# A change to a kernel

A Trainium2 kernel in Tile. Each change is traced through the code before it is run; then its result is given, and at the end why.

## The inputs

From the reference program:

~~~python
D_MODEL = 1024
BATCH = 1
SEQ = 512
DEPTH = 1
EPS = 1e-6
POOL_WINDOWS = (2, 4, 8, 16)
POOL_GROUPS = 4
POOL_WIDTH = D_MODEL // 2
POOL_GROUP_DIM = POOL_WIDTH // POOL_GROUPS
DN_HEADS = 8
DN_HEAD_DIM = 128
DN_WIDTH = DN_HEADS * DN_HEAD_DIM
CONV_WIDTH = 4
CHUNK = 64
PEER_HEADS = 8
N_KEYS = 128
N_EXPERTS = N_KEYS * N_KEYS
PEER_TOPK = 16
PEER_HALF = 128
PEER_QUERY_DIM = 2 * PEER_HALF
PEER_BLOCK = 64
SPLIT_POINTS = (
    POOL_WIDTH,
    POOL_WIDTH + 3 * DN_WIDTH,
    POOL_WIDTH + 4 * DN_WIDTH,
    POOL_WIDTH + 4 * DN_WIDTH + DN_HEADS,
    POOL_WIDTH + 4 * DN_WIDTH + 2 * DN_HEADS,
    POOL_WIDTH + 4 * DN_WIDTH + 2 * DN_HEADS + D_MODEL,
)
IN_COLS = POOL_WIDTH + 4 * DN_WIDTH + 2 * DN_HEADS + 2 * D_MODEL
SSD_HEADS = 16
SSD_HEAD_DIM = 64
SSD_INNER = SSD_HEADS * SSD_HEAD_DIM
SSD_GROUPS = 2
SSD_STATE = 128
SSD_CONV = 4
SSD_SCAN_CHUNK = CHUNK
CONV_DIM = SSD_INNER + 2 * SSD_GROUPS * SSD_STATE
SB_HEADS = 16
SB_HEAD_DIM = 64
SB_BLOCK = 128
def setup_inputs(seed=0):
    out = dict(first_inputs(seed))
    for name, value in second_inputs(seed + 1).items():
        if name != "x":
            out[name + "_2"] = value
    return out
def setup_inputs(seed=0):
    import zlib
    import numpy as np
    out = dict(_drawn_inputs(seed))
    spreads = {}
    factors = {'b_gate_2': 8.0, 'conv_b_2': 3.309}
    for name, (base, spread) in spreads.items():
        noise = np.random.default_rng([zlib.crc32(name.encode()), seed]).standard_normal(out[name].shape)
        drawn = base * np.exp(spread * noise) if base else spread * noise
        out[name] = __import__('jax').numpy.asarray(drawn.astype(out[name].dtype))
    for name, factor in factors.items():
        out[name] = (out[name] * factor).astype(out[name].dtype)
    return out
~~~

## The kernel

This version passes the check below. Parts that the changes do not touch are left out, as marked.

~~~python
from collections import deque
from contextlib import ExitStack
from itertools import zip_longest
import numpy as np
import concourse.bass as bass
import concourse.tile as tile
from concourse import mybir
F32 = mybir.dt.float32
F32R = mybir.dt.float32r
F16 = mybir.dt.float16
BF = mybir.dt.bfloat16
I32 = mybir.dt.int32
U32 = mybir.dt.uint32
AF = mybir.ActivationFunctionType
OP = mybir.AluOpType
# ... lines 16 to 20 left out
S, D = 512, 1024
NT = 4
# ... lines 23 to 32 left out
class Engine:
    def __init__(self, k, i, eng, per_elem):
        self.k, self.i, self.eng, self.per_elem, self.last = k, i, eng, per_elem, []
    def __getattr__(self, name):
        f = getattr(self.eng, name)
# ... lines 38 to 55 left out
                    outs.append(ap.name)
            cost = 0.07 + 0.065 * ("accum_out" in kw) + chained + n * self.per_elem
            self.last = outs
            k.done[self.i] = end = max(k.done[self.i], k.t, start) + cost
            for name in outs:
                k.ready[name] = self.i, end + 0.1
            return f(*args, **kw)
        return call
class Core:
    def __init__(self, k, nc):
        self.nc = nc
        self.vector, self.scalar = Engine(k, 0, nc.vector, 0.00106), Engine(k, 1, nc.scalar, 0.0009)
    def __getattr__(self, name):
        return getattr(self.nc, name)
class K:
    def __init__(self, tc, ctx, a, plan=None):
        self.tc, self.ctx, self.a = tc, ctx, a
        self.done, self.ready, self.counting, self.forced = [0.0, 0.0], {}, True, False
        self.nc = Core(self, tc.nc)
        self.n = 0
        self.plan, self.rec, self.late_low = plan, [], None
# ... lines 77 to 83 stand in the diff
        self.n += 1
        return f"{s}_{self.n}"
    def dump(self, name, ap):
        if name in self.a:
            self.nc.sync.dma_start(out=self.a[name], in_=ap)
    def spawn(self, gen, delay=0.0, slack=1.5):
        task = [gen, self.t + delay, slack]
        self.bg.append(task)
        return task
    def when(self, t):
        while self.t < t and not self.forced:
            yield t - self.t
    def dve(self, lat=0.2):
        return self.when(self.done[0] + lat)
    def act(self, lat=0.2):
        return self.when(self.done[1] + lat)
    def step(self, task):
        try:
            d = next(task[0])
# ... lines 103 to 115 left out
    def drain(self, task):
        nested, self.nest = self.nest, True
        forced, self.forced = self.forced, self.forced or nested
        while task in self.bg:
            if task[1] > self.t and not nested:
                self.t = task[1]
                for o in list(self.bg):
                    if o is not task:
                        while o[1] <= self.t and self.step(o):
                            pass
            if task in self.bg:
                self.step(task)
        self.nest, self.forced = nested, forced
# ... lines 129 to 132 left out
    def mm(self, ps, l, r, **kw):
        n = 1
        for d in r.shape[1:]:
            n *= d
        self.nc.tensor.matmul(ps, l, r, **kw)
        self.t += max(n, 64) * (4 if r.dtype == F32 else 1) / 2400
        self.ready[ps.name] = None, self.t + 0.2
    def tr(self, ps, src, ident):
        self.nc.tensor.transpose(ps, src, ident)
        self.t += 0.11
        self.ready[ps.name] = None, self.t + 0.2
    @staticmethod
    def all(steps):
        for _ in steps:
            pass
    def rsqrt(self, pool, out, v, tag):
        self.all(self.rsqrt_steps(pool, out, v, tag))
# ... lines 150 to 169 left out
    def root_table(self):
        self.nc.scalar.preload_act_table_set("sqrt_and_others")
    def normed(self, v, pairs, two):
# ... lines 173 to 177 left out
        for k, (dst, src) in enumerate(pairs):
            if two and k % 2:
                self.nc.scalar.activation(dst, src, AF.Copy, scale=rs[:, k:k + 1])
# ... lines 181 to 188 left out
    def split(self, src, hi, lo, scale=None):
        nc = self.nc
        if scale is None:
            nc.scalar.copy(hi, src)
            nc.vector.tensor_tensor(lo, src, hi.bitcast(F32), OP.subtract)
        else:
            nc.scalar.activation(hi, src, AF.Copy if isinstance(scale, float) else AF.Identity, scale=scale)
            nc.vector.scalar_tensor_tensor(out=lo, in0=src, scalar=scale, in1=hi.bitcast(F32),
                                           op0=OP.mult, op1=OP.subtract)
    def fetch(self, i):
        if self.plan is None or i in self.fetched or i >= len(self.plan) or not self.raws:
            return
        name, idx = self.plan[i]
# ... lines 202 to 207 left out
    def part(self, i):
        if i in self.parted:
            return
        self.parted.add(i)
        if self.plan is not None:
            if i < len(self.plan):
                self.emit_part(i)
            return
        self.done[1] = max(self.done[1], self.t) + 0.07 + 1024 * self.nc.scalar.per_elem
        if self.l_dve(i):
            self.done[0] = max(self.done[0], self.t, self.done[1] + 0.1) + 0.07 + 1024 * self.nc.vector.per_elem
    def emit_part(self, i):
# ... lines 220 to 227 left out
        eng = self.nc.vector if self.l_dve(i) else self.nc.gpsimd
        low = lambda: eng.tensor_tensor(l, raw, h.bitcast(F32), OP.subtract)
        low() if self.late_low is None else self.late_low.append(low)
        self.parts[i] = (h, l)
        self.fetched[i] = None
        if self.more or any(raw is r for r in self.raw2):
            self.raws.append(raw)
    def ahead(self, part=True):
        if part:
            self.part(self.cur + 1)
        if self.plan is not None:
            for k in range(self.cur + 2, self.cur + 8):
                self.fetch(k)
    def slab(self, name, *idx):
        i = self.cur
        self.cur += 1
        self.rec.append((name, idx))
        assert self.plan is None or self.plan[i] == (name, idx)
        self.part(i)
        if self.plan is None:
            self.plan, self.counting = self.rec, False
            self.emit_part(i)
            self.plan, self.counting = None, True
        h, l = self.parts.pop(i)
        src = self.a[name][idx]
        if len(src.shape) == 3:
            c = src.shape[1]
            return h.rearrange("p (c w) -> p c w", c=c), l.rearrange("p (c w) -> p c w", c=c)
        return h, l
    def mm3(self, ps, terms, mid=None):
        n = 3 * len(terms)
        i = 0
        for (lh, ll, rh, rl) in terms:
            for l, r in ((lh, rh), (lh, rl), (ll, rh)):
                self.mm(ps, l, r, start=(i == 0), stop=(i == n - 1))
                i += 1
            if i % 6 == 0:
                self.pump()
            if mid and i == n // 2:
                mid()
    def proj_feat(self, name, idxs, act, consume, bufs=2, mid=None):
        ah, al = act
        chunk = lambda x, c: x[c] if isinstance(x, list) else x[:, c, :]
        j = 0
        idxs = list(idxs)
        if self.pending:
            (feat, halves, lag, tag), self.pending = self.pending, None
            first, idxs, j = idxs[:2], idxs[2:], 2
            hl = [self.slab(name, first[0])]
            pss = [self.pmm.tile([128, 512], F32, name=self.nm("pf"), tag=tag[0], bufs=tag[1]) for _ in first]
            lag = (2, lag)
            tok = lambda x, half: x.rearrange("p (n t) -> p n t", n=NT)[:, half[0]:half[1] + 1:half[1] - half[0], :]
            for s in range(16 + lag[1]):
                if s == max(lag[1] - 4, 1):
                    hl.append(self.slab(name, first[1]))
                    self.cur -= 1
                if s == 10 and self.spare:
                    self.part(self.cur + 1)
                if s == 8:
                    self.all(self.prep.pop(0))
                if s < 16:
                    feat(s % 8, halves[s // 8])
                for jj in range(2):
                    k = s - lag[jj]
                    if 0 <= k < 16:
                        h, l = hl[jj]
                        c, half = k % 8, halves[k // 8]
                        for n, (x, y) in enumerate(((l, ah), (h, al), (h, ah))):
                            self.mm(tok(pss[jj], half), x[:, c, :], tok(y[:, c, :], half), start=(k == 0 and n == 0),
                                    stop=(k == 15 and n == 2), skip_group_check=True)
                    if k == 15:
                        self.ahead()
                        self.cur += 1 - jj
                        consume(jj, pss[jj])
                if s and self.prep and next(self.prep[0], self) is self:
                    self.prep.pop(0) if s > 8 else None
            while self.prep:
                self.all(self.prep.pop(0))
# ... lines 306 to 316 left out
    def proj_tok(self, name, i, act, consume, tag=("mm", 2), last=False):
# ... lines 318 to 325 left out
        for hf, t in order:
            if hf not in hl:
                hl[hf] = self.slab(name, i, hf)
                if last and hf:
                    self.cur -= 1
            h, l = hl[hf]
            sl = slice(t * 128, t * 128 + 128)
            for c in range(4):
                lh, ll = ah[:, 4 * hf + c, sl], al[:, 4 * hf + c, sl]
                for n, (x, y) in enumerate(((ll, h), (lh, l), (lh, h))):
                    self.mm(pst[t // per][:, t % per, :], x, y[:, c, :],
                            start=(hf == 0 and c == 0 and n == 0 and t % per == 0),
                            stop=(hf == 1 and c == 3 and n == 2 and t % per == per - 1),
                            skip_group_check=True)
            self.pump()
            if t == NT - 1:
                self.ahead(not last or hf == 0)
                if last and hf == 0:
                    self.cur += 1
            if hf == 1 and t % per == per - 1:
                consume(t + 1 - per, pst[t // per])
    def proj_wide(self, name, i, act, consume, last=False):
# ... lines 348 to 353 left out
        for q, t in order:
            if q not in hl:
                hl[q] = self.slab(name, i, q)
                if last and q == 3:
                    self.cur -= 1
# ... lines 359 to 365 left out
            if t == NT - 1:
                self.ahead(not last or q < 3)
                if last and q == 2:
                    self.cur += 1
            if q == 3:
                consume(t, pst[t])
    def feat(self, src, dh, dl, scale, pool=None):
        def chunk(c, tiles=range(NT)):
            ps = (pool or self.pmm).tile([128, 512], F32, name=self.nm("tp"), tag="tp", bufs=2)
            for t in tiles:
                self.tr(ps[:, t * 128:(t + 1) * 128], src[:, t, c * 128:(c + 1) * 128], self.ident)
            step = tiles[1] - tiles[0]
            ts = lambda x: x.rearrange("p (n t) -> p n t", n=NT)[:, tiles[0]:tiles[-1] + 1:step, :]
            self.split(ts(ps), ts(dh[:, c, :]), ts(dl[:, c, :]), scale(c))
        return chunk
    def silu2(self, dst, ps):
        self.nc.scalar.activation(dst, ps, AF.Tanh, scale=0.5)
        self.nc.vector.scalar_tensor_tensor(out=dst, in0=dst, scalar=1.0, in1=ps, op0=OP.add, op1=OP.mult)
    def softplus(self, pool, out, x, tag):
# ... lines 385 to 395 left out
        nc.scalar.activation(e, ab, AF.Exp, scale=-1.0)
# ... lines 397 to 406 left out
    def consts(self):
        nc, a = self.nc, self.a
        self.ctx.enter_context(self.tc.manual_schedule())
        cp = self.ctx.enter_context(self.tc.tile_pool(name="consts", bufs=1))
        self.cp = cp
        self.ident = cp.tile([128, 128], F32, name="ident")
# ... lines 413 to 418 left out
        self.big = self.ctx.enter_context(self.tc.tile_pool(name="big", bufs=1))
    def more_consts(self):
# ... lines 421 to 432 left out
        nc.vector.tensor_copy(self.identb, self.ident)
        yield
        self.pick = cp.tile([128, 16], F32R, name="pick")
        nc.vector.tensor_tensor(self.pick, self.ident[:, 0:16], self.ident[:, 32:48], OP.add)
        self.fold = cp.tile([128, 16], F32, name="fold")
        nc.vector.tensor_tensor(self.fold, self.ident[:, 0:16], self.ident[:, 16:32], OP.add)
# ... lines 439 to 448 left out
    def block1_(self):
        nc, a, tc = self.nc, self.a, self.tc
        vec = self.vec
        with ExitStack() as ctx:
# ... lines 453 to 461 left out
            def norm(t0):
                for t in (t0, t0 + 1):
                    nc.sync.dma_start(out=x_t[:, t, :], in_=a["x"][t * 128:(t + 1) * 128, :])
                    if t == 0:
                        nc.sync.dma_start(out=self.ident, in_=a["c_ident"])
# ... lines 467 to 482 left out
            self.root_table()
            first, second = norm(0), norm(2)
            next(first)
            nc.sync.dma_start(out=self.vec, in_=a["vec"])
            self.fetch(0)
            next(second)
            self.fetch(1)
            next(first)
            self.late_low = []
            self.part(0)
            self.prep = [second, self.more_consts(), narrow_cols()]
            self.all(first)
            for low in self.late_low:
                low()
            self.late_low = None
# ... lines 498 to 519 left out
            def gate_b(i):
# ... lines 521 to 526 left out
                def put_g(j, ps):
                    nc.scalar.activation(sg, ps, AF.Tanh, scale=0.5)
# ... lines 529 to 532 left out
            self.drain(bg0)
# ... lines 534 to 543 left out
            self.drain(bg1)
# ... lines 545 to 563 left out
            def put_h(i):
                def f(t, ps):
# ... lines 566 to 571 left out
                    if i == 1 and t % 2:
                        pairs = [(hn[:, k, :], h_out[:, k, :]) for k in (t - 1, t)]
                        self.prep = [self.normed(self.mean_eps(ss[:, t - 1:t + 1]), pairs, t == 1)]
                        if t == 1:
                            for _ in range(2):
                                next(self.prep[0])
                    elif i == 1 and t == 2:
                        self.part(self.cur + 1)
                        self.all(self.prep[0])
                return f
            self.root_table()
# ... lines 583 to 586 left out
    def narrow(self, xn, whl, out, bufs):
        xnh, xnl = xn
        ps = self.pmm.tile([128, 512], F32, name=self.nm("pn"), tag="sc", bufs=bufs)
        for c in range(8):
            self.mm(ps[0:32], whl[:, c, :], xnh[:, c, :], start=(c == 0), stop=False, skip_group_check=True)
            self.mm(ps[0:16], whl[:, c, 0:16], xnl[:, c, :], start=False, stop=(c == 7), skip_group_check=True)
# ... lines 593 to 597 left out
    def decay_rates(self, pba, narrow):
# ... lines 599 to 602 left out
        nc.scalar.activation(beta, pba[:, :, 0:8], AF.Exp, scale=-1.0)
# ... lines 604 to 624 left out
        nc.scalar.activation(ng, pg[:, 0, :], AF.Copy, scale=-1.0)
# ... lines 626 to 637 left out
    def conv(self, f, ps, base, nf, out, bias=None):
        nc, vec = self.nc, self.vec
        self.convs = [task for task in self.convs if task in self.bg]
        while len(self.convs) > (1 if len(out.shape) == 2 else 3):
            self.drain(self.convs.pop(0))
        cw = lambda j: vec[:, base + j * nf + f:base + j * nf + f + 1]
        y = self.wk.tile([128, 512], F32, name=self.nm("cy"), tag="cy", bufs=5)
        nc.scalar.activation(y, ps, AF.Identity, scale=cw(3), **({} if bias is None else dict(bias=bias)))
# ... lines 646 to 651 left out
        def silu():
            yield from self.dve(0.1)
            nc.scalar.activation(out, y, AF.Tanh, scale=0.5)
# ... lines 655 to 658 left out
    def pool_in(self, xn):
        nc, a, vec = self.nc, self.a, self.vec
        wk = self.wk
# ... lines 662 to 665 left out
        def pool(gi, xa):
# ... lines 667 to 680 left out
            nc.vector.scalar_tensor_tensor(out=p[:, 16:], in0=s[:, 32:], scalar=1.0 / win, in1=xa[:, 32:],
                                           op0=OP.mult, op1=OP.subtract)
            inv = self.row[:, R_INV + 16 * gi:R_INV + 16 * gi + 16]
            nc.vector.tensor_tensor(p[:, :16], s[:, 16:32], inv, OP.mult)
            nc.vector.tensor_tensor(p[:, :16], p[:, :16], xa[:, 16:32], OP.subtract)
            yield from self.dve(0.3)
            py = self.pmm.tile([128, 512], F32, name=self.nm("py"), tag="tp", bufs=2)
# ... lines 688 to 695 left out
    def pool_up(self, xn, merged, blocks):
        nc, wk = self.nc, self.wk
        yh, yl = self.yhl
        for i in blocks:
            sg = wk.tile([128, 528], F32, name=self.nm("sga"), tag="sg", bufs=4)[:, :512]
            def put_g(j, ps, sg=sg):
                nc.scalar.activation(sg, ps, AF.Tanh, scale=0.5)
# ... lines 703 to 706 left out
            if self.pool_last in self.bg:
                self.drain(self.pool_last)
# ... lines 709 to 727 left out
    def delta_qk(self, gi, g, xn, first, bg):
        nc, wk, sm, dn = self.nc, self.wk, self.sm, self.dn
# ... lines 730 to 733 left out
        def late(hh, j, silu):
            yield from silu
            pk = self.pmm.tile([128, NT, 128], F32, name=self.nm("pk"), tag="tp", bufs=2)
            for n in range(NT):
                self.tr(pk[:, n, :], qk[:, hh, n, j, :], self.ident)
# ... lines 739 to 744 left out
        def norms():
            while len(tasks) < 2 * HG or not self.forced and any(task in self.bg for task in tasks):
                yield 0.4
            for task in tasks:
                if task in self.bg:
                    self.drain(task)
# ... lines 751 to 774 left out
    def delta_v(self, gi, g, xn):
        nc, wk = self.nc, self.wk
        h0 = 4 * gi
        vs = g["vs"]
        def late(hh, vt, silu):
# ... lines 780 to 783 left out
            for n in range(NT):
                self.tr(pv[:, n, :], vt[:, n * 128:(n + 1) * 128], self.ident)
# ... lines 786 to 788 left out
        def putv(hh, ps):
            vt = wk.tile([128, 512], F32, name=self.nm("vt"), tag="cy", bufs=5)
            self.convs.append(self.spawn(late(hh, vt, self.conv(16 + h0 + hh, ps, V_CW, 24, vt))))
        self.proj_feat("w_in_t", range(20 + h0, 24 + h0), xn, putv)
    def delta_bg(self, gi, g, zs):
        nc, wk, sm, dn = self.nc, self.wk, self.sm, self.dn
# ... lines 795 to 833 left out
        W = wk.tile([128, 32, 32], F32, name=self.nm("W"), tag="W")
# ... lines 835 to 844 left out
        for m in range(31):
# ... lines 846 to 850 left out
            nc.vector.tensor_tensor(V[:, :nj, m + 1:], V[:, :nj, m + 1:], tmp, OP.subtract)
# ... lines 852 to 885 left out
        nc.scalar.activation(Uu[0:32, :, 32:64], pz[0:32], AF.Copy, scale=-1.0)
        nc.scalar.activation(Uu[64:96, :, 96:128], pz2[64:96], AF.Copy, scale=-1.0)
# ... lines 888 to 890 left out
        for u8 in range(2):
            us = slice(8 * u8, 8 * u8 + 8)
            pt = self.pmm.tile([64, 8, 64], F32, name=self.nm("pt64"), tag="sc", bufs=4)
            for u in range(8):
                self.tr(pt[:, u, :], Uu[0:64, 8 * u8 + u, 0:64], self.ident[0:64, 0:64])
# ... lines 896 to 908 left out
        for u8 in range(2):
# ... lines 910 to 916 left out
            nc.scalar.activation(Uu[0:64, us, 64:128], pz, AF.Copy, scale=-1.0)
# ... lines 918 to 991 left out
        for hh in range(HG):
            yield from self.when(made[hh])
            ps = self.pmm.tile([128, 512], F32, name=self.nm("tpo"), tag="sc", bufs=4)
            for t in range(NT):
                self.tr(ps[:, t * 128:(t + 1) * 128], vs[:, t, hh, :], self.ident)
# ... lines 997 to 1002 left out
    def peer_(self):
# ... lines 1004 to 1007 left out
        with ExitStack() as ctx:
# ... lines 1009 to 1017 left out
            wf = big.tile([128, D], F32, name="wf", tag="A")
            nc.sync.dma_start(out=wf, in_=a["brow"][:, B_FFN:B_FFN + D].to_broadcast([128, D]))
# ... lines 1020 to 1040 left out
            qs, made, gather = [], [], []
# ... lines 1042 to 1048 left out
            def selects():
                ready = deque()
                for hh in range(H1):
# ... lines 1052 to 1058 left out
                    for t in range(NT):
# ... lines 1060 to 1063 left out
                        if t == 0 and hh % 4 == 3:
                            yield from self.route(0, slice(hh - 3, hh + 1))
                            if hh == 3:
                                gather.append(self.spawn(self.gather(hn), slack=30.0))
                        if t == 2 and len(made) >= 2 * hh + 4 and made[2 * hh + 3] <= self.t:
                            ready.append(scores(hh + 1))
            def put_q(j, ps):
                if j == 0:
                    nc.vector.tensor_tensor(hn[:, 0, :], hn[:, 0, :], wf, OP.mult)
# ... lines 1073 to 1082 left out
            self.l_dve = lambda i: False
            sel = self.spawn(selects())
            self.proj_feat("w_q_t", range(16), (hnh, hnl), put_q)
            def chain():
                while sel in self.bg:
                    yield 1.0
                self.l_dve = lambda i: True
# ... lines 1090 to 1112 left out
            self.drain(routing)
# ... lines 1114 to 1123 left out
            def weigh(act, g):
                b4 = lambda t_: t_.rearrange("p n (b t) -> p b n t", t=32)
                w = wk.tile([128, 2, ND], F32, name=self.nm("wr"), tag="pr", bufs=1)
                whl = wk.tile([128, 2, 2, ND], F32R, name=self.nm("whl"), tag="st", bufs=2)
                nc.vector.tensor_tensor(b4(w), b4(act), g, OP.mult)
                nc.scalar.copy(whl[:, 0], w)
                nc.vector.tensor_tensor(whl[:, 1], w, whl[:, 0].bitcast(F32), OP.subtract)
                return [(whl[:, 0, k], whl[:, 1, k]) for k in range(2)]
            self.nup = 0
            def up(*items, then=None):
                hl = [self.slab("up_t", i) for i, _ in items]
                n = len(items)
                for t in range(3):
                    sl = slice(t * 128, t * 128 + 128)
                    for j, (_, (wh, wl)) in enumerate(items):
                        uh, ul = hl[j]
                        for k, (l, r) in enumerate(((wh, uh), (wh, ul), (wl, uh))):
                            for f in range(2):
                                self.mm(ys[t][:, f, :], l[:, sl], r[:, f * 512:(f + 1) * 512],
# ... lines 1143 to 1149 stand in the diff
                if self.nup == NE - 11:
                    self.more = False
                    self.raws = deque(r for r in self.raws if any(r is b for b in self.raw2))
                self.ahead()
                if self.nup == NE - 3:
# ... lines 1155 to 1161 stand in the diff
                if n0 < NE:
                    stage(load)
                else:
                    load()
                ib += 1
            ctx2.close()
            py = ctx.enter_context(tc.tile_pool(name="pps2", bufs=1, space=PSUM))
            ys = [py.tile([128, 2, 512], F32, name=f"y{t}") for t in range(1, NT)]
            self.pace = (NE * 18 * 512 / 2400 - self.pace2) / (256 - self.ngather)
            def pair(i):
                r = weigh(ar[:, (i // 4) % 2, i % 4:i % 4 + 2, :], gr[:, (i // 4) % 2, :, i % 4:i % 4 + 2, :])
# ... lines 1173 to 1179 stand in the diff
                up(two[0])
                if i == NE - 4:
# ... lines 1182 to 1203 stand in the diff
    def top16(self, *rows):
        nc = self.nc
        for src, tmp, vo, io in rows:
            nc.vector.max(out=vo[:, 0:8], in_=src)
        for src, tmp, vo, io in rows:
            nc.vector.max_index(out=io[:, 0:8], in_max=vo[:, 0:8], in_values=src)
        for src, tmp, vo, io in rows:
            nc.vector.match_replace(out=tmp, in_to_replace=vo[:, 0:8], in_values=src, imm_value=-3e38)
        for src, tmp, vo, io in rows:
            nc.vector.max(out=vo[:, 8:16], in_=tmp)
        for src, tmp, vo, io in rows:
            nc.vector.max_index(out=io[:, 8:16], in_max=vo[:, 8:16], in_values=tmp)
    def route(self, t, hs=slice(0, H1)):
        nc, wk = self.nc, self.wk
        W = lambda n, shp, dt=F32, b=1: wk.tile(shp, dt, name=self.nm(n), tag=n, bufs=b)
        nh = hs.stop - hs.start
# ... lines 1220 to 1232 left out
        nc.vector.tensor_tensor(flat(dz), flat(z)[:, :, 2:34], flat(z)[:, :, 0:32], OP.subtract)
# ... lines 1234 to 1246 left out
        nc.vector.tensor_tensor(gate, tv, tv[:, :, 0:1].to_broadcast(s8), OP.subtract)
# ... lines 1248 to 1289 left out
    def gates(self, t, Gd):
        nc, wk = self.nc, self.wk
        i12, gate = self.eidg
        W = lambda n, shp, dt=F32, b=1: wk.tile(shp, dt, name=self.nm(n), tag=n, bufs=b)
        yield from self.dve()
        ps = self.ptp.tile([128, 4, 128], F32, name=self.nm("pt3"), tag="tp", bufs=2)
        self.tr(ps[:, 0, :], i12[:, 0], self.ident)
        self.tr(ps[:, 1, :], i12[:, 1], self.ident)
        self.tr(ps[:, 2, :], gate.rearrange("p h k -> p (h k)"), self.ident)
        TI, TG = (W(n, [128, 64, 2, 2], F16) for n in ("TI", "TG"))
        part = lambda t_: t_.rearrange("p k (a b) -> p k a b", b=2)
        nc.scalar.copy(TI.rearrange("p a k b -> p k a b"), part(ps[:, 0:2]))
        hi, lo = TG[:, :, 0], TG[:, :, 1]
        g = ps[:, 2].rearrange("p (a b) -> p a b", b=2)
        nc.scalar.activation(hi, g, AF.Copy, scale=GS)
        yield 2.0
        nc.vector.scalar_tensor_tensor(out=lo, in0=g, scalar=GS, in1=hi, op0=OP.mult, op1=OP.subtract)
        def finish(b, s, stg, oh, o1):
            ps = self.ptp.tile([128, 8, 128], F32, name=self.nm("pg8"), tag="gb", bufs=2)
            for q in range(8):
                for k in range(2):
                    self.mm(ps[:, q], oh[:, q // 2, 1, q % 2::2], o1[:, q // 2, k, q % 2::2], start=(k == 0), stop=(k == 1))
            nc.scalar.activation(stg[:, :, 8 * s:8 * s + 8].rearrange("p i t -> p t i"), ps, AF.Copy, scale=1 / GS)
# ... lines 1313 to 1317 left out
        for b in range(4):
            stg = self.big.tile([128, 128, 32], F32, name=self.nm("stg"), tag="DH"[b % 2])
            for s in range(4):
                x, begin = 16 * b + 4 * s, self.t
                col = lambda t_: t_[:, x:x + 4].rearrange("p a k b -> p (a k) b")[:, :, None, :].to_broadcast(shp)
                oh = W("oh0", [128, 4, 2, 128], F32, 2).bitcast(F16)
                o1 = W("o12", [128, 4, 2, 128], F32, 2).bitcast(F16)
                flat = lambda t_: t_.rearrange("p a k (i b) -> p (a k) i b", b=2)
                nc.vector.tensor_tensor(flat(oh), iota, col(TI), OP.is_equal)
                nc.vector.tensor_tensor(flat(o1), oh[:, :, 0:1].to_broadcast([128, 4, 2, 256]), col(TG), OP.mult)
                yield from self.dve()
                finish(b, s, stg, oh, o1)
                yield from self.when(begin + self.gpace)
    def gather(self, hn):
        nc, a, wk = self.nc, self.a, self.wk
# ... lines 1333 to 1357 left out
        for n, (kind, s) in enumerate(items):
# ... lines 1359 to 1371 left out
            yield self.pace
# ... lines 1373 to 1380 left out
    def decay_rows(self, gr, gw, nh, bufs):
        nc = self.nc
        ps = self.pmm.tile([128, 512], F32, name=self.nm("pgr"), tag="sc", bufs=bufs)
# ... lines 1384 to 1386 left out
        nc.vector.tensor_tensor(gr[32:32 + nh], ps[32:32 + nh], gr[32:32 + nh].bitcast(F32), OP.subtract)
    def decay(self, pd, gr, nh, col, nb, out):
        nc = self.nc
        self.mm(pd, self.identb, self.mnegb[:, None, :].to_broadcast([128, NT, 128]),
                start=True, stop=False, skip_group_check=True)
        self.mm(pd, self.pick[:, col:col + 1].to_broadcast([128, 128]),
                gr.rearrange("p (n i) -> p n i", n=NT), start=False, stop=True, skip_group_check=True)
# ... lines 1394 to 1398 left out
    def block2_(self):
# ... lines 1400 to 1402 left out
        TK = lambda n, tag, dt=F32: big.tile([128, NT, D], dt, name=n, tag=tag)
        with ExitStack() as ctx:
# ... lines 1405 to 1408 left out
            xn = x2h, x2l = B8("x2h", "F", F32R), B8("x2l", "G", F32R)
            self.pending = self.feat(self.xs, x2h, x2l, lambda c: vec[:, V_NPRE + c:V_NPRE + c + 1]), ((1, 2), (0, 3)), 6, ("sc", 2)
            self.x2 = self.h
            self.spawn(self.block_input())
            self.wdt = wk.tile([128, 8, 32], F32R, name="ws2hl", tag="wshl")
            self.bc = wk.tile([128, 4, 512], F32, name="bc", tag="bc")
            self.bt = wk.tile([128, 2, NT, 128], F32, name="bt", tag="bt")
            third = big.tile([128, 2, 1024], F32R, name="third", tag="C")
            self.spare = third[:, 0], third[:, 1]
            zt, yt, vt, og = TK("zt", "A"), TK("yt", "B"), TK("v2t", "H"), B8("og", "D")
            late = None
            def turn(src, dst, copy, silu):
                yield from silu
                pt = self.pmm.tile([128, NT, 128], F32, name=self.nm("ptb"), tag="tp", bufs=2)
                for n in range(NT):
                    self.tr(pt[:, n, :], src[:, n * 128:(n + 1) * 128], self.ident)
# ... lines 1425 to 1430 stand in the diff
                    silu = turn(self.bc[:, j, :], self.bt[:, j], nc.scalar.copy, silu)
                self.convs.append(self.spawn(silu))
            self.proj_feat("w_in2_t", range(8, 12), xn, put_bc)
            self.scan_rates(xn)
            xt = TK("xt", "C")
            def put_xs(f, ps):
                nonlocal late
                y = wk.tile([128, 512], F32, name=self.nm("xsf"), tag="cy", bufs=5)
                silu = self.conv(f, ps, V_CW2, 12, y, bias=vec[:, V_CB2 + f:V_CB2 + f + 1])
                late = self.spawn(turn(y, xt[:, :, f * 128:(f + 1) * 128], nc.vector.tensor_copy, silu))
                self.convs.append(late)
            self.proj_feat("w_in2_t", range(0, 8), xn, put_xs)
            scan = self.spawn(self.scan(xt, yt, late))
            for i in range(4):
                self.proj_tok("w_z2_t", i, xn,
                              lambda t, ps, i=i: self.silu2(zt[:, t:t + 2, i * 256:i * 256 + 256], ps),
                              tag=("mm" if i else "sd", 2))
            for i in range(4):
                self.proj_tok("w_v2_t", i, xn,
                              lambda t, ps, i=i: nc.scalar.copy(vt[:, t:t + 2, i * 256:i * 256 + 256], ps))
            yf = {}
            norm = self.spawn(self.scan_norm(scan, yt, zt, yf, B8))
            self.proj_feat("w_in2_t", range(28, 36), xn, lambda j, ps: self.silu2(og[:, j, :], ps))
            sgs = [self.gate2(xn, 36 + i, i) for i in range(4)]
            self.drain(norm)
# ... lines 1456 to 1460 left out
                               nc.vector.scalar_tensor_tensor(out=merged[:, i, :], in0=sgs[i], scalar=1.0, in1=ps,
                                                              op0=OP.add, op1=OP.mult))
            self.dump("d_m1", merged)
        with ExitStack() as ctx:
            wk = self.wk = ctx.enter_context(tc.tile_pool(name="bwk", bufs=1))
            self.pmm = ctx.enter_context(tc.tile_pool(name="bps", bufs=1, space=PSUM))
            oh, ol = B8("oh2", "C", F32R), B8("ol2", "A", F32R)
            self.trilr = wk.tile([128, 128], F32R, name="trilr")
            nc.vector.scalar_tensor_tensor(out=self.trilr, in0=self.triu, scalar=-1.0, in1=self.ones, op0=OP.add,
                                           op1=OP.mult)
            nc.vector.tensor_tensor(self.trilr, self.trilr.bitcast(F32), self.ident, OP.subtract)
            self.nonesr = wk.tile([128, 128], F32R, name="nonesr")
            nc.vector.tensor_scalar(self.nonesr, self.ones, -1.0, None, op0=OP.mult)
            nc.scalar.preload_act_table_set("natural_log_exp_and_others")
            self.qk = {}
            lanes = [self.stick(s_, vt, og, oh, ol) for s_ in range(2)]
# ... lines 1477 to 1483 stand in the diff
                    T = lambda n, b=1: wk.tile([128, 512], F32R, name=self.nm(n), tag=f"{n}{which}", bufs=b)
                    hl, lo = (T("qa"), T("qb", 2 - which)), klow if which else [T("ql")] * 2
                    half = (slice(0, 64), slice(64, 128))
                    for s_ in range(2):
                        nc.scalar.activation(hl[s_][half[s_]], ps[half[s_]], AF.Copy, scale=scale)
                        if which:
                            nc.scalar.dma_start(out=hl[s_][half[1 - s_]].bitcast(F32), in_=hl[s_][half[s_]].bitcast(F32))
                    def rest():
                        for s_ in range(2):
                            nc.vector.scalar_tensor_tensor(out=lo[s_][half[s_]], in0=ps[half[s_]], scalar=scale,
                                                           in1=hl[s_][half[s_]].bitcast(F32), op0=OP.mult, op1=OP.subtract)
                        if not which:
                            for s_ in range(2):
                                nc.sync.dma_start(out=hl[s_][half[1 - s_]].bitcast(F32), in_=lo[s_][half[s_]].bitcast(F32))
                    self.rest = rest
                    self.qk[f, which] = hl, lo
# ... lines 1500 to 1510 left out
            for f in range(9):
                def mid0():
                    if f < 8:
                        go(0)
                    if f:
                        go(1)
                    if f < 8:
                        go(0)
                def mid1():
                    go(1)
                    go(0)
                    go(1)
                if f:
                    go(0)
                    if f < 8:
                        self.rest()
                filler(f + 1, 0, mid0)
                if f:
                    go(1)
                if f < 7:
                    self.rest()
                if f < 8:
                    filler(f + 1, 1, mid1)
            NG = 4
            for sg in sgs:
                nc.scalar.activation(sg, sg, AF.Tanh)
            self.dump("d_oh", oh.bitcast(F32))
            mh, ml = B8("m2h", "D", F32R), B8("m2l", "H", F32R)
            while len(sgs) < NG:
                sgs.append(self.gate2(xn, 44 + len(sgs), 8 + len(sgs)))
            for i in range(8):
                if i >= NG:
                    sgs.append(self.gate2(xn, 44 + i, 8 + i))
                def put_y(j, ps, i=i):
                    sg = sgs[i]
                    nc.vector.scalar_tensor_tensor(out=sg, in0=sg, scalar=1.0, in1=ps, op0=OP.add, op1=OP.mult)
                    nc.vector.tensor_tensor(merged[:, i, :], merged[:, i, :], sg, OP.add)
                    self.split(merged[:, i, :], mh[:, i, :], ml[:, i, :], 0.5)
                self.proj_feat("w_sb_t", [i], (oh, ol), put_y)
        with ExitStack() as ctx:
            wk = self.wk = ctx.enter_context(tc.tile_pool(name="cwk", bufs=1))
            self.pmm = ctx.enter_context(tc.tile_pool(name="cps", bufs=1, space=PSUM))
# ... lines 1553 to 1558 left out
            self.root_table()
# ... lines 1560 to 1573 left out
            def finish_after(t):
                if t == 1:
                    self.all(norms(0, 2))
                    finish(0)
                elif t == 2:
                    self.all(norms(2, 1))
                    finish(1)
                elif t == 3:
                    last = norms(3, 1)
                    next(last)
                    finish(2)
                    self.all(last)
                    finish(3, 2)
            def put_o(i):
                def f(t, ps):
                    sl = slice(i * 512, i * 512 + 512)
                    nc.scalar.activation(junk, ps, AF.Square, accum_out=ss[:, t, i:i + 1])
                    nc.vector.tensor_tensor(out[:, t, sl], ps, wpost[:, sl], OP.mult)
                    if i == 1:
                        finish_after(t)
# ... lines 1594 to 1601 stand in the diff
            self.nc.vector.scalar_tensor_tensor(out=self.xs[:, t, :], in0=v, scalar=1.0, in1=v, op0=OP.mult, op1=OP.mult,
                                                accum_out=acc)
        else:
            self.nc.scalar.activation(self.xs[:, t, :], v, AF.Square, accum_out=acc)
    def last_norms(self):
        self.square(1, 3)
        yield
        yield
        yield from self.norm_pair(0, 3)
    def norm_pair(self, t, u):
        nc = self.nc
        ss, v1 = self.ss2[:, :, t:u + 1:u - t], self.v1[:, t:u + 1:u - t]
        v = self.cp.tile([128, 2], F32, name=self.nm("me"), tag="me2", bufs=2)
        nc.vector.tensor_scalar(v1, ss[:, 0], 1.0 / D, EPS, op0=OP.mult, op1=OP.add)
        nc.vector.tensor_scalar(v, ss[:, 1], 1.0 / D, None, op0=OP.mult)
        nc.vector.scalar_tensor_tensor(out=v, in0=v1, scalar=EPS, in1=v, op0=OP.mult, op1=OP.add)
# ... lines 1618 to 1624 stand in the diff
            yield 2.0
    def scan_rates(self, xn):
        nc, a, sm, wk = self.nc, self.a, self.sm, self.wk
        pdt = self.pmm.tile([128, NT, 16], F32, name="pdt", tag="sc", bufs=2)
        narrow = self.narrow(xn, self.wdt, pdt, 2)
        sh = [128, NT, 16]
        T = lambda n, dt=F32: sm.tile(sh, dt, name=n)
        r = self.sr = {n: T(n) for n in ("dt", "ncs", "ecs", "egl", "dtd")}
        def rates():
            yield from narrow
            yield 0.8
            tb = T("tb2")
            rowb = lambda c: self.row[:, None, c:c + 16].to_broadcast(sh)
            nc.vector.tensor_tensor(tb, pdt, rowb(R_DTB2), OP.add)
            self.softplus(sm, r["dt"], tb, "sp2")
            ea = sm.tile([128, 16], F32, name="ea2")
            nc.scalar.activation(ea, self.row[:, R_AL2:R_AL2 + 16], AF.Exp)
# ... lines 1642 to 1653 left out
            nc.scalar.activation(r["ncs"], pg[:, 0, :], AF.Copy, scale=-1.0)
# ... lines 1655 to 1664 left out
        nc, wk, r, bc, bt = self.nc, self.wk, self.sr, self.bc, self.bt
# ... lines 1666 to 1761 left out
    def gate2(self, xn, slab, col, mid=None, fn=AF.Tanh):
        sg = self.wk.tile([128, 512], F32, name=self.nm("sg2"), tag="sg", bufs=4)
        self.proj_feat("w_in2_t", [slab], xn, lambda j, ps: self.nc.scalar.activation(
            sg, ps, fn, scale=0.5, bias=self.hbg[:, col:col + 1]), mid=mid)
        return sg
    def stick(self, s_, vt, og, oh, ol):
        nc, wk = self.nc, self.wk
        ds = slice(64 * s_, 64 * s_ + 64)
        seg = [(0, 512), (512, 384), (1024, 256), (896, 128)]
        parts = [slice(0, 512), slice(512, 1280)]
        W = lambda n, dt=F32: wk.tile([128, 1280], dt, name=self.nm(n), tag=n, bufs=1)
        for f in range(8):
            q, (k, kl) = self.qk[f, 0][0][s_], self.qk[f, 1]
            k, kl = k[s_], kl[s_]
            ps = self.pmm.tile([128, 3, 512], F32, name=self.nm("psb"), tag=f"sb{s_}", bufs=1)
            ps = ps.rearrange("p b c -> p (b c)")
            for kb in range(NT):
                c, n = seg[kb]
                self.mm(ps[:, c:c + 128], self.identb, self.msb, start=(kb != 3), stop=False, skip_group_check=True)
            for kb in range(NT):
                c, n = seg[kb]
                ks = slice(kb * 128, kb * 128 + 128)
                self.mm(ps[:, c:c + n], k[:, ks], q[:, kb * 128:512], start=False, stop=False, skip_group_check=True)
                self.mm(ps[:, c:c + n], kl[:, ks], q[:, kb * 128:512], start=False, stop=False, skip_group_check=True)
# ... lines 1786 to 1790 left out
                nc.scalar.activation(e[:, p], e[:, p], AF.Ln, bias=1.0)
            hi, lo = W("sbh", F32R), W("sbl", F32R)
            for p in parts:
                nc.vector.tensor_tensor(e[:, p], e[:, p], ps[:, p], OP.max)
                nc.vector.tensor_copy(hi[:, p], e[:, p])
                nc.vector.tensor_tensor(lo[:, p], e[:, p], hi[:, p].bitcast(F32), OP.subtract)
                if p is parts[0]:
                    yield
            yield
            for t_ in (hi, lo):
                for kb in range(NT):
                    c, n = seg[kb]
                    for kk in range(kb, NT):
                        cc, nn = seg[kk]
                        self.mm(ps[:, c + n - nn:c + n], self.trilr if kk == kb else self.nonesr, t_[:, cc:cc + nn],
                                start=False, stop=(kk == NT - 1 and t_ is lo), skip_group_check=True)
            e = W("sbw")
# ... lines 1808 to 1822 stand in the diff
        self.block1()
        self.peer()
        self.block2()
def tile_cols(w, width=128):
    k, n = w.shape
    return np.ascontiguousarray(w.reshape(k // 128, 128, n // width, width).transpose(2, 1, 0, 3))
def tile_tok(w):
    k, n = w.shape
    return np.ascontiguousarray(w.reshape(2, 4, 128, n // 256, 256).transpose(3, 0, 2, 1, 4))
def tile_wide(w):
    k, n = w.shape
    return np.ascontiguousarray(w.reshape(4, 2, 128, n // 512, 512).transpose(3, 0, 2, 1, 4))
def layout(inp):
    g = {k: np.asarray(v) for k, v in inp.items()}
    f32 = np.float32
    o = {}
    o["x"] = g["x"].reshape(S, D)
# ... lines 1840 to 1888 left out
def emit(nc, a, run, plan=None, wrap=None):
    with tile.TileContext(nc) as tc:
        with ExitStack() as ctx:
            k = K(tc, ctx, a, plan)
# ... lines 1893 to 1895 left out
            return k.rec
# ... lines 1897 to 1906 left out
def program(arrays, outs, run, wrap=None):
    nc = new_core()
    plan = emit(nc, tensors(nc, arrays, outs), run)
    nc = new_core()
    emit(nc, tensors(nc, arrays, outs), run, plan, wrap)
# ... lines 1912 to 1918 left out
~~~

## The check

Each version is built for the chip and then run in the instruction-level simulator with its race detector on. The run must end, and the outputs must be finite and agree with the reference within bounds. A version can fail by a data race, a semaphore race, a deadlock, NaN or inf, wrong values, a read of memory that it has not written, or a refusal by the build. The simulator fills memory that was never written with NaN and refuses most reads of bytes that still belong to an earlier tile. Tile gives a tile its slot at its first write; tiles of one tag take their slots in the order in which the code first writes them, while other ready work may be reordered; a deadlock over slots is found when the kernel is built. The race detector takes semaphore waits and drains, with what follows from them, as order. Queue order serves between TensorE's matmuls and transposes, except in the row-tile case below; on another engine it does not order a compute instruction's write after an earlier compute instruction's read, whatever the distance. It also counts as data races, when nothing orders them, two engines on one PSUM bank and 32-partition quadrant, reads included; two matmuls from different row tiles of one tiling mode into one bank and quadrant; and two Pool instructions in which different Q7 cores both read or both write the same 16 partitions, the cores being counted from each operand's start partition. A wait on an engine's compute instruction covers its earlier compute instructions. Most reads of SBUF or PSUM bytes last written under another tensor's name are refused, padding included.

## Change 1, to the kernel above

~~~diff
--- before.py
+++ after.py
@@ -77,7 +77,7 @@
         self.fetched, self.parts, self.parted, self.cur = {}, {}, set(), 0
         self.t, self.bg, self.nest = 0.0, [], False
         self.pending, self.prep, self.convs = None, [], []
-        self.pace, self.pace2, self.gpace = 4.2, 1.0, 4.0
+        self.pace, self.pace2, self.gpace = 4.2, 3.0, 4.0
         self.rpace, self.space, self.routed = 3.4, 2.2, 0
         self.l_dve, self.spare = (lambda i: True), None
     def nm(self, s):
@@ -1143,7 +1143,7 @@
                                         start=(self.nup == 0 and k == 0), stop=(self.nup + j == NE - 1 and k == 2))
                         self.pump()
                         if t == 2 and j < n - 1:
-                            self.part(self.cur + 1)
+                            then(t, j)
                     if then:
                         then(t)
                 self.nup += n
@@ -1155,7 +1155,6 @@
                     assert not any(r is x for r in self.fetched.values() for x in xraw + hraw)
                     self.wf = xraw[0]
                     nc.sync.dma_start(out=self.wf, in_=a["brow"][:, B_FIN:B_FIN + D].to_broadcast([128, D]))
-                    self.l_dve = lambda i: False
             ib = 0
             while n0 < NE or ib < 2:
                 load = (lambda: load_s(ib)) if ib < 2 else None
@@ -1173,7 +1172,6 @@
                 if i % 4 == 2:
                     load_s(i // 4 + 2)
                 return [(i + k, r[k]) for k in range(2)]
-            self.root_table()
             pend = pair(0)
             for i in range(0, NE - 2, 2):
                 two, pend = pend, pair(i + 2)
@@ -1182,22 +1180,32 @@
                     self.spare = [hnh[:, 2 * k:2 * k + 2, :].rearrange("p c t -> p (c t)") for k in range(2)]
                     self.part(self.cur + 2)
                 up(two[1])
+            self.drain(gather[0])
+            self.root_table()
+            self.late_low = []
             self.part(self.cur + 2)
-            self.drain(gather[0])
             self.hw = big.tile([128, NT, D], F32, name="hw", tag="D")
             self.xs = big.tile([128, NT, D], F32, name="xs", tag="A")
-            self.weigh_tile(0, nc.gpsimd)
-            self.square(0, 0)
-            def add(t):
+            def add(t, j=None):
+                if j == 0:
+                    self.all(self.norm_pair(1, 2))
+                    self.part(self.cur + 1)
+                    self.weigh_tile(0)
+                    self.square(0, 0)
+                    self.square(1, 0)
+                if j is not None:
+                    return
                 h2 = h[:, t + 1, :].rearrange("p (f d) -> p f d", f=2)
                 nc.vector.tensor_tensor(h2, h2, ys[t], OP.add)
-                self.weigh_tile(t + 1, nc.gpsimd if t == 2 else nc.vector)
+                self.weigh_tile(t + 1)
                 self.square(0, t + 1)
                 if t < 2:
                     self.square(1, t + 1)
-                else:
-                    self.square(1, 0)
-                    self.all(self.norm_pair(1, 2))
+                if t == 1:
+                    for low in self.late_low:
+                        low()
+                    self.late_low = None
+                if t == 2:
                     self.prep = [self.last_norms()]
             up(*pend, then=add)
             self.dump("d_hy", h)
@@ -1425,6 +1433,7 @@
                 copy(dst, pt)
             def put_bc(j, ps):
                 if j == 1:
+                    self.l_dve = lambda i: False
                     self.split(ws, self.wdt[:, :, 0:16], self.wdt[:, :, 16:32])
                 silu = self.conv(8 + j, ps, V_CW2, 12, self.bc[:, j, :], bias=vec[:, V_CB2 + 8 + j:V_CB2 + 9 + j])
                 if j < 2:
@@ -1477,7 +1486,12 @@
             klow = [wk.tile([128, 512], F32R, name=f"klow{s_}") for s_ in range(2)]
             for s_ in range(2):
                 nc.vector.memset(klow[s_][64 - 64 * s_:128 - 64 * s_].bitcast(F32), 0.0)
-            go = lambda s_: next(lanes[s_], None)
+            self.turned = None
+            def go(s_):
+                todo, self.turned = self.turned, None
+                next(lanes[s_], None)
+                if todo:
+                    todo()
             def qk_slab(f, which, mid):
                 def put(j, ps):
                     scale = (0.125, 1.0)[which]
@@ -1594,8 +1608,8 @@
                 return f
             for i in range(2):
                 self.proj_wide("w_out_t", i, (mh, ml), put_o(i), last=(i == 1))
-    def weigh_tile(self, t, eng=None):
-        (eng or self.nc.vector).tensor_tensor(self.hw[:, t, :], self.h[:, t, :], self.wf, OP.mult)
+    def weigh_tile(self, t):
+        self.nc.vector.tensor_tensor(self.hw[:, t, :], self.h[:, t, :], self.wf, OP.mult)
     def square(self, k, t, vector=False):
         v, acc = (self.h, self.hw)[k][:, t, :], self.ss2[:, k, t:t + 1]
         if vector:
@@ -1618,7 +1632,7 @@
         yield from self.normed(v, [(self.xs[:, k, :], self.hw[:, k, :]) for k in (t, u)], t == 1)
     def block_input(self):
         r1 = self.sm.tile([128, NT], F32, name="r1")
-        yield 14.0
+        yield 60.0
         self.rsqrt(self.sm, r1, self.v1, "rt4")
         for t in range(NT):
             self.nc.vector.tensor_scalar(self.h[:, t, :], self.hw[:, t, :], r1[:, t:t + 1], None, op0=OP.mult)
@@ -1808,15 +1822,26 @@
             for p in parts:
                 nc.scalar.activation(e[:, p], ps[:, p], AF.Exp)
             yield
-            for kb in range(NT):
-                c, n = seg[kb]
-                self.mm(ps[:, kb * 128:512], vt[:, kb, f * 128:f * 128 + 128], e[:, c:c + n],
-                        start=(kb == 0), stop=(kb == NT - 1), skip_group_check=True)
-            nc.vector.tensor_tensor(og[ds, f, :], og[ds, f, :], ps[ds, 0:512], OP.mult)
+            h = 2 * f + s_
+            o = ps[:, 1280:1536].rearrange("p (n d) -> p n d", n=NT)
+            for qb in range(NT):
+                for kb in range(qb + 1):
+                    c = seg[kb][0] + (qb - kb) * 128
+                    self.mm(o[:, qb, :], e[:, c:c + 128], vt[:, kb, h * 64:h * 64 + 64],
+                            start=(qb == 0), stop=(kb == qb), skip_group_check=True)
+            if not s_:
+                self.otok = wk.tile([128, NT, 128], F32, name=self.nm("otok"), tag="otok", bufs=1)
+            ot = self.otok
+            nc.vector.tensor_copy(ot[:, :, ds], o)
             if s_:
-                nc.scalar.activation(oh[:, f, :], og[:, f, :], AF.Copy, scale=0.5)
-                nc.vector.scalar_tensor_tensor(out=ol[:, f, :], in0=og[:, f, :], scalar=0.5, in1=oh[:, f, :].bitcast(F32),
-                                               op0=OP.mult, op1=OP.subtract)
+                def turned(f=f, ps=ps, ot=ot):
+                    for n in range(NT):
+                        self.tr(ps[:, n * 128:n * 128 + 128], ot[:, n, :], self.ident)
+                    nc.vector.tensor_tensor(og[:, f, :], og[:, f, :], ps[:, 0:512], OP.mult)
+                    nc.scalar.activation(oh[:, f, :], og[:, f, :], AF.Copy, scale=0.5)
+                    nc.vector.scalar_tensor_tensor(out=ol[:, f, :], in0=og[:, f, :], scalar=0.5,
+                                                   in1=oh[:, f, :].bitcast(F32), op0=OP.mult, op1=OP.subtract)
+                self.turned = turned
             yield
     def main(self):
         self.consts()
~~~

### Trace

1. Hunks in order.
- `pace2` goes from 1.0 to 3.0.
- `up` calls `then(t, j)` in place of `self.part(self.cur + 1)`.
- `l_dve = False` moves from the PEER tail into `put_bc`.
- `root_table` moves after `drain(gather[0])`, and `late_low` is opened there.
- `add` gains `j`. At j=0 it does norm_pair(1,2), part, weigh_tile(0) and the squares of tile 0. At t=1 it flushes the lows.
- `go` becomes a function that pops `self.turned`.
- `weigh_tile` is VectorE only, and `block_input` yields 60.0.
- `stick` writes its output token-major into `ps[:, 1280:1536]` (bank 2 of the three-bank `psb`, tag `sb{s_}`, bufs=1) and copies it to `otok` (bufs=1). For lane 1 it stores a closure `turned` that transposes into `ps[:, 0:512]` and writes og, oh and ol.

2. `pace2` alters emission timing, and through `self.pace` the gather's spacing: `(NE*18*512/2400 - pace2)/(256 - ngather)`. `self.drain(gather[0])` still finishes the gather before `self.hw` and `self.xs` are written. The gather body is left out.

3. `then(t, j)` is reached for `t == 2 and j < n - 1`. Other `up` calls pass one item, so n=1 and j<0 never holds, and `then=None` is never called there. The last call has two items, so it fires once, at j=0, t=2. Is hw[1], hw[2] ready for norm_pair(1,2)? `then(0)` weighs tile 1 and squares (0,1),(1,1); `then(1)` does the same for tile 2. Both precede t=2, so ss2 at columns 1:3 is written. `self.wf` is loaded at NE-3, before this.

4. `late_low`: opened as [] before `self.part(self.cur + 2)` and flushed at t=1, where it is set to None. `part(cur+1)` at j=0, t=2 then emits its low at once. Is a low read before it is flushed? In `up`, `self.slab` for the last pair precedes the loops. Its first slab was parted by an earlier `ahead`, and its second is the `cur + 2` part taken earlier. During that call `cur` has moved by 2, so the part made just before is either the next projection's or the pair's second. At `self.part(self.cur + 2)` the pair occupies cur and cur+1, so cur+2 is the following slab, which the pair's matmuls do not read. Its low comes at t=1, before its use.

5. `l_dve = False` later: the lows in between go to VectorE instead of GpSimd. Both are legal on SBUF operands.

6. Operands in `stick`. `e[:, c:c+128]` with `c = seg[kb][0] + (qb-kb)*128`: qb=0 gives 0. qb=1 gives 128, 512. qb=3 gives 384, 768, 1152, 896. Each is the query block qb of key block kb, inside 1280. `vt[:, kb, h*64:...]` with h=2f+s_ is the half that `ds` selected before. The product is queries × 64, so `o` is [128,4,64], 256 columns at 1280..1535, all in bank 2. Values agree.

7. Accumulation bits: qb=0, kb=0 has start and clears bank 2. The score segment 1024..1279 there has been read by Exp. qb=1, kb=0 finds its bits clear and overwrites, and kb=1 adds. The Trainium skill's PSUM page gives that rule: a matmul without the first flag overwrites where the bit is clear. The groups use disjoint columns, so sharing the bank is correct.

8. In `turned`, the transposes write bank 0 of the old `ps` after the Exps. The tensor_tensor has one PSUM input, which is legal on VectorE.

9. When does `turned` run relative to the `psb` slots? First count resumes. Printed yields of `stick` per f: after parts[0] (1), after the hi/lo loop (2), after the last Exps (3), at the end (4). Lines 1786-1790 and the body of `filler` are left out, so the count needs a cross-check. Printed calls for lane 1: f=0 gives 2 (mid1). f=1..7 give 4 each (mid0, the bare `go(1)`, mid1 twice), 28. f=8 gives 2. The sum is 32 = 8 heads × 4 yields. Lane 0: 3 + 28 + 1 = 32. The counts match four yields and one call of each mid.

10. Run lane 1 by hand. Iteration f=0: mid1's first go(1) is stage 1 of f=0 and its third go is stage 2. Iteration f=1: top go(0); mid0: go(0), go(1) = stage 3, go(0); then `if f: go(1)` = stage 4. This stage does the o matmuls and the copy to `ot`, then sets `self.turned = turned`. `go` took `todo` before `next`, so nothing is emitted in this call.

11. The next go: `self.rest()`, then `filler(2, 1, mid1)`, whose mid1 begins with `go(1)`. It takes `todo = turned(f=0)`, then executes `next(lanes[1], None)`, which is stage 1 of f=1 for lane 1. That stage allocates `psb` with `tag=f"sb{s_}", bufs=1` and first-writes it with `self.mm(ps[:, c:c + 128], self.identb, self.msb, ...)`, then the score matmuls, then the Exp/Ln work up to the first yield. Only afterwards does `todo()` run, with `self.tr(ps[:, n*128:...], ...)` on the old `ps` of f=0.

12. Question: can the new tile take its slot? Tag sb1 has one slot. The old tile is released after all its accessors, and these include the four transposes and the VectorE multiply in `turned`. The new tile's first matmul waits for that release. The transposes stand behind that matmul on the same TensorE queue. `consts` enters `manual_schedule()`, so the written order is kept, and tiles of a tag are written in code order in any case. The matmul waits for the transposes and the transposes wait behind the matmul: a cycle over one slot.

13. Would a different phase avoid it? If lane 1's stage 4 fell on mid0's go(1), the next go would be lane 0's and the order would be legal. That needs an extra lane 1 resume in left-out lines. `qb` with two buffers for which=0 fits lane 1's stage 1 coming in mid1, after the next q has been written. The phase of step 10 stands on the printed lines.

14. The end: at f=8 the bare `go(1)` is resume 32, stage 4 of f=7. It stores `turned(f=7)`, and no go follows in the printed lines. oh[:,7,:] and ol[:,7,:] would never be written, yet `proj_feat("w_sb_t", [i], (oh, ol), ...)` reads all eight chunks. This second fault would be a read of bytes that belong to earlier C and A tiles.

15. `otok`, bufs=1: lane 0's stage 4 for f=1 comes at the top of iteration 2, after `turned(f=0)` was emitted in mid1 of iteration 1. That slot closes.

16. Weighing: the slot cycle of step 12 is met first, at build, on every schedule. The missing last `turned` of step 14 would show only in a run. The residual doubt is the left-out body of `filler` and lines 1786-1790. The forecast is a deadlock over the `sb1` slot.

Verdict before the run: it deadlocks (chance of passing: 7 in 100).

### Result

The version deadlocked.

~~~text
DeadlockException: Deadlock detected!
Tile psb_2060_18570 (needed by I-18571, InstMatmult from kernel.py::137) is waiting for a slot of tag 'sb1' of pool 'bps' (bufs=1); all of that tag's slots are held by psb_2038_18368.
If the tiles on a line above must be live at the same time, raise bufs= for their tag or give some of them another tag.
  line 1941, in kernel: nc = program(arrays, {"out": (S, D)}, K.main)
  line 1934, in program: plan = emit(nc, tensors(nc, arrays, outs), run)
  line 1915, in emit: with tile.TileContext(nc) as tc:
~~~

## Trying a fix

Steps 11 and 12 found it: psb_2060_18570, needed by I-18571, waits for the one 'sb1' slot that psb_2038_18368 holds until the deferred transposes. `go` has to call `todo` before `next`. Step 14's missing last flush needs one more `go(1)` after the loop.

~~~diff
--- before.py
+++ after.py
@@ -1490,7 +1490,7 @@
             def go(s_):
                 todo, self.turned = self.turned, None
-                next(lanes[s_], None)
                 if todo:
                     todo()
+                next(lanes[s_], None)
             def qk_slab(f, which, mid):
                 def put(j, ps):
@@ -1546,4 +1546,5 @@
                 if f < 8:
                     filler(f + 1, 1, mid1)
+            go(1)
             NG = 4
             for sg in sgs:
~~~

The old tile's transposes and multiply now precede the first matmul of the next `sb1` tile, so its release needs nothing behind that matmul. The extra `go(1)` emits the closure of head pair 7 and then resumes an ended generator, which returns None. `otok` is still read before lane 0 renews it. The risk lies in what the build deadlock hid: the reordered tail with `late_low`, and races in left-out lines. A pass is likely. Chance of passing: 85 in 100.

The patched version passed the check.

The run confirms that the patched version builds and passes the simulator check; it was not run on a chip. The patch cures the fault: `todo()` still runs one resume after it is stored, and only its place behind the next head's first stage is given up. The extra `go(1)` was not tested alone. "resumes an ended generator" is false: lane 1 is suspended at its last `yield`, and this resume ends it. A call of the stored closure directly before `filler(f + 1, 1, mid1)` would also come before the next `sb1` tile's first write. That form was not run, and the closure of the last head pair would still need its own call, since that line is not reached at `f` = 8.

## Why change 1 failed

With one buffer, the next tile's first write waits until every access of the old tile is done, so no access of the old tile may have to follow that write. Here the transposes had to: they are written behind it on the same TensorE queue. The message gives the slot rule; `manual_schedule()` and the code give the order. Before the change, lane 1's last stage multiplied `og` by `ps` before its `yield`, so no access of a `psb` was left for a later resume.

On a chip. The build stops while the instructions are being ordered, so no program exists and nothing reaches a chip.

The trace in hindsight. The forecast was right, by the real cause. Steps 10 to 12 decided it. The recount agrees: lane 1 has 2 + 28 + 2 = 32 resumes, lane 0 has 3 + 28 + 1 = 32, against 8 heads of four printed yields each.

Steps 9 and 13 rested on the left-out body of `filler` and lines of `stick`; the message fits their phase. Step 14's second fault, `turned` for the last head never called, was not run by itself. The patched version does not have it, since a `go(1)` follows the loop.

To carry over. When a change defers the last reads or writes of a tile into a stored closure, find where the closure is emitted against the next first write under the same tag, above all with `bufs=1`. Check also that the closure stored last is called at all.
